# A change to a kernel

A Trainium2 kernel in Tile. Each change is traced through the code before it is run; then its result is given, and at the end why.

## The inputs

From the reference program:

~~~python
D_MODEL = 1024
BATCH = 1
SEQ = 128
DEPTH = 2
DEC_BATCH = 1
DEC_SEQ = 512
PAST_LEN = 128
GRID_W = 64
A_HEADS = 4
A_DH = 64
A_W = A_HEADS * 2 * A_DH
B_HEADS = 8
B_KV = 2
B_DH = 64
B_W = B_HEADS * B_DH
C_GROUPS = 4
C_W = 512
C_GW = C_W // C_GROUPS
POOL_WINDOWS = (2, 4, 8, 16)
A_Q = 2 * A_HEADS * A_DH
A_K = 2 * A_HEADS * A_DH
A_V = A_HEADS * 2 * A_DH
B_Q = B_HEADS * B_DH
B_K = B_KV * B_DH
B_V = B_KV * B_DH
IN_W = A_Q + A_K + A_V + B_Q + B_K + B_V + C_W
D_FF = 2816
Q_BLOCK = 128
ROPE_THETA = 10000.0
ROPE_F = A_DH // 4
EPS = 1e-6
kernel_name = 'hybrid_diffusion_prefix_ctx_step'
_drawn_inputs = setup_inputs
def setup_inputs(seed: int = 0) -> dict:
    key = jax.random.key(seed)
    ks = iter(jax.random.split(key, 48))
    D, L = D_MODEL, DEPTH
    def nrm(shape, scale):
        return scale * jax.random.normal(next(ks), shape, jnp.float32)
    return {
        'x_prompt': nrm((BATCH, SEQ, D), 1.0),
        'x_sample': nrm((DEC_BATCH, DEC_SEQ, D), 1.0),
        'cache_diff_k': nrm((DEC_BATCH, L, PAST_LEN, 2, A_HEADS, A_DH), 1.0),
        'cache_diff_v': nrm((DEC_BATCH, L, PAST_LEN, A_HEADS, 2 * A_DH), 1.0),
        'cache_gqa_k': nrm((DEC_BATCH, L, PAST_LEN, B_KV, B_DH), 1.0),
        'cache_gqa_v': nrm((DEC_BATCH, L, PAST_LEN, B_KV, B_DH), 1.0),
        'c': nrm((DEC_BATCH, D), 1.0),
        'c_ctx': nrm((D,), 1.0),
        'norm1_g': 1.0 + nrm((L, D), 0.1),
        'norm2_g': 1.0 + nrm((L, D), 0.1),
        'w_mod': nrm((L, D, 6 * D), 0.5 * D ** -0.5),
        'b_mod': nrm((L, 6 * D), 0.02),
        'w_in': nrm((L, D, IN_W), D ** -0.5),
        'qn_a': 1.0 + nrm((L, A_DH), 0.1),
        'kn_a': 1.0 + nrm((L, A_DH), 0.1),
        'qn_b': 1.0 + nrm((L, B_DH), 0.1),
        'kn_b': 1.0 + nrm((L, B_DH), 0.1),
        'lam_q1': nrm((L, A_DH), 0.1),
        'lam_k1': nrm((L, A_DH), 0.1),
        'lam_q2': nrm((L, A_DH), 0.1),
        'lam_k2': nrm((L, A_DH), 0.1),
        'subln_g': 1.0 + nrm((L, 2 * A_DH), 0.1),
        'w_pool': nrm((L, C_GROUPS, C_GW, C_GW), C_GW ** -0.5),
        'pool_scale': 1.0 + nrm((L, C_W), 0.1),
        'w_br_a': nrm((L, A_W, D), A_W ** -0.5),
        'w_br_b': nrm((L, B_W, D), B_W ** -0.5),
        'w_br_c': nrm((L, C_W, D), C_W ** -0.5),
        'w_gate': nrm((L, D, 3 * D), D ** -0.5),
        'b_gate': nrm((L, 3 * D), 0.02),
        'w_out': nrm((L, D, D), D ** -0.5),
        'w_up': nrm((L, D, 2 * D_FF), D ** -0.5),
        'conv_w': nrm((L, 3, 2 * D_FF), 3 ** -0.5),
        'conv_b': nrm((L, 2 * D_FF), 0.02),
        'w_down': nrm((L, D_FF, D), D_FF ** -0.5),
    }
def setup_inputs(seed=0):
    import zlib
    import numpy as np
    out = dict(_drawn_inputs(seed))
    spreads = {}
    factors = {'cache_diff_k': 2.849,
     'cache_gqa_k': 8.0,
     'cache_gqa_v': 8.0,
     'qn_a': 6.943,
     'qn_b': 8.0,
     'lam_q1': 8.0,
     'lam_k1': 8.0,
     'lam_q2': 3.58,
     'lam_k2': 8.0,
     'subln_g': 3.492,
     'pool_scale': 2.858,
     'b_gate': 8.0,
     'conv_b': 7.686}
    for name, (base, spread) in spreads.items():
        noise = np.random.default_rng([zlib.crc32(name.encode()), seed]).standard_normal(out[name].shape)
        drawn = base * np.exp(spread * noise) if base else spread * noise
        out[name] = jnp.asarray(drawn.astype(out[name].dtype))
    for name, factor in factors.items():
        out[name] = (out[name] * factor).astype(out[name].dtype)
    return out
~~~

## The kernel

This version passes the check below. Parts that the changes do not touch are left out, as marked.

~~~python
import math
from contextlib import ExitStack
from itertools import chain
import numpy as np
import concourse.bass as bass
import concourse.tile as tile
from concourse import mybir
from concourse._compat import with_exitstack
from concourse.masks import make_identity
F32 = mybir.dt.float32
F32R = mybir.dt.float32r
AF = mybir.ActivationFunctionType
ALU = mybir.AluOpType
AX = mybir.AxisListType
PSUM = bass.MemoryType.PSUM
DRAM = bass.MemoryType.DRAM
P = 128
D = 1024
ND = 8
NP = 128
NS = 512
T = NP + NS
L = 2
F_T = 22
# ... lines 25 to 37 stand in the diff
def _segs(a, b):
    out = []
    if a < NP:
        out.append((a, min(b, NP), 0))
# ... lines 42 to 45 left out
def trunk_kernel(ctx: ExitStack, tc: tile.TileContext, a: dict):
    nc = tc.nc
    dma = nc.sync.dma_start
    vec, act, pool, pe = nc.vector, nc.scalar, nc.gpsimd, nc.tensor
    def tp(name, bufs=1, stack=None, **kw):
        return (stack or ctx).enter_context(
# ... lines 52 to 77 stand in the diff
        dma(v, a["vecs"][l])
# ... lines 79 to 85 stand in the diff
        eng.tensor_tensor(out=lo, in0=x, in1=hi.bitcast(F32), op=ALU.subtract)
    def load_w(src, cols, eng=vec):
        st = wp.tile([P, 1024], F32, tag="st", name="st", bufs=3)
        dma(st[:, :cols], src)
        hi = wp.tile([P, 1024], F32R, tag="wh", name="wh")
        lo = wp.tile([P, 1024], F32R, tag="wl", name="wl")
        split(st[:, :cols], hi[:, :cols], lo[:, :cols], eng)
        return hi, lo
    def mm3(out, sh, sl, mh, ml, start, stop):
        pe.matmul(out, sl, mh, start=start, stop=False)
        pe.matmul(out, sh, ml, start=False, stop=False)
        pe.matmul(out, sh, mh, start=False, stop=stop)
# ... lines 98 to 146 stand in the diff
            out=t, in0=mods[l][:, sc:sc + 8, :], scalar=1.0,
            in1=vecs[l][:, vcol:vcol + 8].unsqueeze(2).to_broadcast([P, 8, 2]), op0=ALU.add, op1=ALU.mult)
        return t
    class Acc:
        def __init__(self, pl, w, eng=pool):
            self.pl, self.w, self.eng, self.acc = pl, w, eng, None
        def add(self, x, last=False):
            sq = self.pl.tile([P, 384], F32, tag="sq", name="sq", bufs=2)
            act.activation(sq[:, :self.w], x, AF.Square)
            if self.acc is None:
                self.acc = self.pl.tile([P, 384], F32, tag="acc", name="acc", bufs=2)
                vec.tensor_copy(self.acc[:, :self.w], sq[:, :self.w])
            else:
                eng = vec if last else self.eng
                eng.tensor_tensor(out=self.acc[:, :self.w], in0=self.acc[:, :self.w], in1=sq[:, :self.w], op=ALU.add)
    def bcast_rstd(pl, sq, w, scale, ps):
        n = (w + P - 1) // P
        st = ps_t.tile([P, 8], F32, tag="p", name="stat")
# ... lines 165 to 170 stand in the diff
        vec.tensor_scalar(out=ms[:, :full], in0=st[:, :full], scalar1=scale, scalar2=EPS, op0=ALU.mult, op1=ALU.add)
        powr(rr[:, :full], ms[:, :full])
        if n > full:
            m = w - full * P
            vec.tensor_scalar(out=ms[:m, full:n], in0=st[:m, full:n], scalar1=scale, scalar2=EPS,
                              op0=ALU.mult, op1=ALU.add)
            pool.tensor_tensor(out=rr[:m, full:n], in0=ms[:m, full:n], in1=mhalf[:m, :1], op=ALU.pow)
        for j in range(n):
            m = min(P, w - j * P)
# ... lines 180 to 209 stand in the diff
            lt = ap.tile([P, 2, 64], F32, tag="sq", name="lt", bufs=4)
            lam2 = small.tile([P, 2], F32, tag="lam2", name="lam2", bufs=1)
            nlam = small.tile([P, 1], F32, tag="nlam", name="nlam", bufs=1)
            vec.tensor_tensor(out=lt[:, 0], in0=rows[:, 4], in1=rows[:, 5], op=ALU.mult)
# ... lines 214 to 219 left out
            for kind in range(2):
                g = small.tile([P, 2, 64], F32, tag=f"gain{kind}", name=f"gain{kind}", bufs=1)
                vec.tensor_scalar_mul(out=g[:, 0], in0=rows[:, 2 * kind], scalar1=0.125)
                vec.tensor_copy(g[:, 1], rows[:, 2 * kind + 1])
                gains.append(g)
            subg = small.tile([P, 1], F32, tag="subg", name="subg", bufs=1)
# ... lines 226 to 233 stand in the diff
                dma(sin, a["sin"])
                vec.tensor_tensor(out=ct, in0=cos.unsqueeze(2).to_broadcast([P, 4, 2, 64]),
                                  in1=g.unsqueeze(1).to_broadcast([P, 4, 2, 64]), op=ALU.mult)
                for h in range(2):
# ... lines 238 to 258 left out
            def unit(kind, idx, tabs, w, out, prefetch):
# ... lines 260 to 298 left out
                for tt in range(5):
# ... lines 300 to 316 left out
                    sq = ap.tile([P, 5, 64], F32, tag="sq", name="sqq", bufs=4)
                    act.activation(sq[:, :nh], qkr, AF.Square)
                    ss = small.tile([P, 8], F32, tag="ss", name="ss")
# ... lines 320 to 325 left out
                    y = ap.tile([P, 5, 64], F32, tag="sq", name="y", bufs=4)
# ... lines 327 to 339 left out
                    else:
                        y2 = ap.tile([P, 5, 64], F32, tag="sq", name="y2", bufs=4)
# ... lines 342 to 351 left out
                        for j in range(2):
                            vec.tensor_tensor(out=dup[:, :nh, j], in0=y[:, :nh],
                                              in1=rr[:, :nh].unsqueeze(2).to_broadcast([P, nh, 64]), op=ALU.mult)
                    late_tr = (dup.rearrange("p h a d -> p h (a d)"), nh, nq, qk, slot)
                transposes(*late_tr)
# ... lines 357 to 370 stand in the diff
                        for j, kk in enumerate((4, 2)):
                            for c in range(2):
                                pe.matmul(ss[:, c, :320], qs, qk[:, kk + i, c * 320:c * 320 + 320],
                                          start=j == 0, stop=j == 1)
                        src, dst = ss[:, :, :320], e.rearrange("p (c n) -> p c n", c=2)
                        vec.tensor_reduce(out=nm[:, i:i + 1], in_=src, axis=AX.XY, op=ALU.max, negate=True)
                    else:
                        for j, kk in enumerate((4, 2)):
                            pe.matmul(ss[:, i, :kn], qs, qk[:, kk + i, k0:k0 + kn], start=j == 0, stop=j == 1)
                        src, dst = ss[:, i, :kn], e[:, :kn]
                        vec.tensor_reduce(out=nm[:, i:i + 1], in_=src, axis=AX.X, op=ALU.max, negate=True)
                    act.activation(dst, src, AF.Exp, bias=nm[:, i:i + 1], accum_out=rs[:, i:i + 1])
                vec.reciprocal(rs, rs)
                vec.tensor_tensor(out=rs[:, 1:2], in0=rs[:, 1:2], in1=nlam, op=ALU.mult)
                vec.tensor_scalar_mul(out=w[:, :kn], in0=w[:, :kn], scalar1=rs[:, 0:1])
                vec.scalar_tensor_tensor(out=w[:, :kn], in0=e1[:, :kn], scalar=rs[:, 1:2], in1=w[:, :kn],
# ... lines 387 to 394 stand in the diff
                    for c in range(2):
                        pe.matmul(ss[:, c, :320], qk[:, h, slot * P:(slot + 1) * P],
                                  qk[:, kk, c * 320:c * 320 + 320], start=j == 0, stop=j == 1)
                vec.tensor_reduce(out=nm[:, 0:1], in_=ss[:, :, :320], axis=AX.XY, op=ALU.max, negate=True)
                act.activation(w.rearrange("p (c n) -> p c n", c=2), ss[:, :, :320], AF.Exp, bias=nm[:, 0:1],
                               accum_out=rs[:, 0:1])
# ... lines 401 to 405 left out
                pl = late.tile([P, 512], F32R, tag="pl", name="pl")
# ... lines 407 to 429 left out
            def tasks_diff(h, qk, vh, vl):
# ... lines 431 to 451 left out
                def x_pair(qp, ws):
# ... lines 453 to 456 left out
                    act.activation(o[:, P + qp * 256:P + (qp + 1) * 256], pv[:, :256], AF.Copy)
                    if qp == 0:
                        return
                    sq = late.tile([P, T], F32, tag="e1", name="sqo", bufs=3)
# ... lines 461 to 467 stand in the diff
                    dma(o_dram[h], o)
                return [(s_ctx, x_ctx)] + [(lambda qp=qp: s_pair(qp), lambda ws, qp=qp: x_pair(qp, ws))
                                           for qp in range(2)]
            def tasks_gqa(gi, qk, v1, v2):
                os = []
                def fold(pv, n, h, dst):
                    tmp = ap.tile([P, 256], F32, tag="fold", name="fold", bufs=1)
                    if h % 2 == 0:
                        act.activation(tmp[:64, :n], pv[64:, :n], AF.Copy)
                        vec.tensor_tensor(out=dst[:64], in0=pv[:64, :n], in1=tmp[:64, :n], op=ALU.add)
                    else:
                        act.activation(tmp[64:, :n], pv[:64, :n], AF.Copy)
# ... lines 480 to 491 stand in the diff
                    w4 = w[:, :512].rearrange("p (h n) -> p h n", h=4)
                    vec.tensor_reduce(out=nm, in_=s4, axis=AX.X, op=ALU.max, negate=True)
                    for h in range(4):
                        act.activation(w4[:, h], s4[:, h], AF.Exp, bias=nm[:, h:h + 1], accum_out=rs[:, h:h + 1])
# ... lines 496 to 541 left out
            def flush():
                while pending:
                    yield from pending.pop()()
# ... lines 545 to 559 left out
            def dense(hi, lo, evac):
                for a0, b0 in CH_A:
                    ps = ps_m.tile([P, 384], F32, tag="mm", name="mmu")
                    for k in range(ND):
                        ks = slice(k * P, (k + 1) * P)
                        mm3(ps[:, :b0 - a0], hi[:, ks], lo[:, ks], hh[:, k, a0:b0], hl[:, k, a0:b0], k == 0, k == 7)
# ... lines 566 to 576 stand in the diff
                for kind, n in items:
                    yield from {"u": in_u, "p": mix, "g": gate}[kind](n)
            def mix(n):
                d = late.tile([P, T], F32, tag="e1", name="d2", bufs=3)
                dma(d, o_dram[8 + n])
                dh = late.tile([P, T], F32R, tag="e1", name="dh", bufs=3)
                dl = late.tile([P, T], F32R, tag="e1", name="dl", bufs=3)
# ... lines 584 to 590 stand in the diff
                    act.activation(o[:, a0:b0], ps[:, :b0 - a0], AF.Copy, scale=vecs[l][:, V_PS + n:V_PS + n + 1])
                    yield 0.45
                dma(o_dram[8 + n], o)
            def in_u(n):
                if True:
                    hi, lo = load_w(a["w_u"][l, n], 1024)
                    wdw = WINDOWS[n]
                    hw = wdw // 2
                    up = late.tile([P, UW], F32, tag="e1", name="up", bufs=3)
# ... lines 600 to 606 left out
                    while step < wdw:
                        nxt = late.tile([P, UW], F32, tag="e1", name="win", bufs=3)
                        m = UW - 2 * step + 1
                        pool.tensor_tensor(out=nxt[:, :m], in0=cur[:, :m], in1=cur[:, step:step + m], op=ALU.add)
                        cur, step = nxt, 2 * step
                    for s0, m in ((U0 - hw, NP), (U1 - hw, NS)):
# ... lines 613 to 625 stand in the diff
                    kind, idx = order[i]
                    u = idx if kind == 0 else 4 + idx
                    weights[i] = [load_w(a["w_unit"][l, u, c], 768) for c in range(4)]
            prefetch(0)
            prev, n_prev, tabs = None, 1.0, {}
            for i, (kind, idx) in enumerate(order):
# ... lines 632 to 635 left out
                items = FILL[i]
                weave(chain(own, fill(items)), 22.0 + 6.5 * len(items), prev, n_prev)
                prev = attend((tasks_diff if kind == 0 else tasks_gqa)(idx, *made))
# ... lines 639 to 647 stand in the diff
            ol = [None] * 4
            def operands():
                for k in range(4):
                    oh[k] = mp.tile([P, T], F32R, tag="oh", name="oh", bufs=4)
                    ol[k] = mp.tile([P, T], F32R, tag="ol", name="ol", bufs=4)
# ... lines 653 to 689 stand in the diff
                                      op=ALU.mult)
                else:
                    vec.tensor_tensor(out=gv, in0=bp[:, :, :320], in1=gv, op=ALU.mult)
                    (pool if bi == 1 else vec).tensor_tensor(out=m32[n], in0=m32[n], in1=gt, op=ALU.add)
        return m32
    def out_phase(l, x, rp, m32, hp, ps_d):
        mh = [hp.tile([P, 8, 320], F32R, tag=f"h{c}", name=f"mh{c}") for c in range(2)]
# ... lines 697 to 710 stand in the diff
                    for k in range(ND):
                        ks = slice(k * P, (k + 1) * P)
                        mm3(ps[:, j, :320], hi[:, ks], lo[:, ks], mh[c][:, k], ml[c][:, k], k == 0, k == 7)
                    for s, e, jj in _segs(a0, b0):
                        vec.scalar_tensor_tensor(out=x[:, n, s:e], in0=ps[:, j, s - a0:e - a0],
                                                 scalar=mods[l][:, 16 + n, jj:jj + 1], in1=x[:, n, s:e],
                                                 op0=ALU.mult, op1=ALU.add)
                    acc.add(x[:, n, a0:b0], n == 7)
            h2h.append(hp.tile([P, 8, 320], F32R, tag=f"h{c}", name=f"h2h{c}"))
# ... lines 720 to 734 stand in the diff
                    mm3(ps[:, c, :320], hi[:, ks], lo[:, ks], h2h[c][:, k], h2l[c][:, k], k == 0, k == 7)
            u = mp.tile([P, T], F32, tag="u", name="u", bufs=2)
            v = mp.tile([P, T], F32, tag="v", name="v", bufs=4)
            cw = [vecs[l][:, V_CW + i * 44 + n:V_CW + i * 44 + n + 1] for i in range(3)]
            act.activation(u.rearrange("p (c n) -> p c n", c=2), ps[:, :, :320], AF.Copy)
            act.activation(v.rearrange("p (c n) -> p c n", c=2), ps[:, :, :320], AF.Identity,
                           bias=vecs[l][:, V_CB + n:V_CB + n + 1], scale=cw[1])
            for s, e in ((0, NP), (NP, T)):
                vec.scalar_tensor_tensor(out=v[:, s + 1:e], in0=u[:, s:e - 1], scalar=cw[0], in1=v[:, s + 1:e],
                                         op0=ALU.mult, op1=ALU.add)
                vec.scalar_tensor_tensor(out=v[:, s:e - 1], in0=u[:, s + 1:e], scalar=cw[2], in1=v[:, s:e - 1],
# ... lines 746 to 751 stand in the diff
        al = mp.tile([P, T], F32R, tag="al", name="al", bufs=8)
        split(va, ah, al)
        return ah, al
# ... lines 755 to 759 left out
    xst = ExitStack()
    xp = tp("xp", 1, xst)
    rp = tp("rp", 2, xst)
    x = xp.tile([P, ND, T], F32, name="x")
    hst = ExitStack()
    hp = tp("h1p", 1, hst, side="right")
    hh = hp.tile([P, ND, T], F32R, name="hh")
# ... lines 767 to 788 stand in the diff
        attention_phase(l, hh, hl)
# ... lines 790 to 803 stand in the diff
            h2h, h2l = out_phase(l, x, rp, m32, hp, ps_d)
# ... lines 805 to 811 stand in the diff
                    for _ in range(3):
                        next(msteps, None)
            for gi, (f0, f1) in enumerate(GROUPS):
                up_to(min(F_T, f1 + 2))
                fs = [ups[f] for f in range(f0, f1)]
                nf = f1 - f0
                last = gi == len(GROUPS) - 1
# ... lines 819 to 825 stand in the diff
                                mm3(ps[:, c, :320], hi[:, ks], lo[:, ks], fs[i][0][:, a0:b0], fs[i][1][:, a0:b0],
                                    i == 0, i == nf - 1)
                        for c, (a0, b0) in enumerate(CH_B):
# ... lines 829 to 831 left out
                if l + 1 < L:
                    hst = ExitStack()
                    hp = tp("h1p", 1, hst, side="right")
                    hh = hp.tile([P, ND, T], F32R, name="hh")
                    hl = hp.tile([P, ND, T], F32R, name="hl")
                    A1 = scale_cols(l + 1, V_N1, 8, "A1")
# ... lines 838 to 844 stand in the diff
                            for i in range(nf):
                                ks = slice(i * P, (i + 1) * P)
                                mm3(ps[:, j, :b0 - a0], hi[:, ks], lo[:, ks], fs[i][0][:, a0:b0],
# ... lines 848 to 858 left out
_OUTS = [
# ... lines 860 to 867 left out
def _constants():
# ... lines 869 to 872 left out
    cos, sin = np.cos(ang), np.sin(ang)
    cos2 = np.concatenate([cos, cos], axis=1)
    sin2 = np.concatenate([-sin, sin], axis=1)
    lay = lambda m: np.ascontiguousarray(m.reshape(4, P, 64).transpose(1, 0, 2)).astype(np.float32)
    edge = np.ones((4, 16), np.float32)
    for g, w in enumerate(WINDOWS):
# ... lines 879 to 896 stand in the diff
        [cols(f["norm1_g"]), cols(f["norm2_g"]), cols(f["b_mod"]), cols(f["b_gate"]),
         cols(f["conv_w"].reshape(L, -1)), cols(f["conv_b"]), cols(f["pool_scale"]), cols(f["subln_g"])], axis=2)
    rows = np.stack([f["qn_a"][:, perm], f["kn_a"][:, perm], f["qn_b"][:, perm], f["kn_b"][:, perm],
                     f["lam_q1"], f["lam_k1"], f["lam_q2"], f["lam_k2"]], axis=1)
    out["rowv"] = np.broadcast_to(rows[:, None], (L, P, 8, 64))
# ... lines 902 to 910 stand in the diff
        c = [256 * aa + h * 64 + perm for aa in range(2)]
        units.append(np.concatenate(c + [512 + v for v in c] + [1024 + h * P + np.arange(P)]))
    for g in range(2):
# ... lines 914 to 920 left out
    br = np.stack([kpn(w, P) for w in brs], axis=1)
# ... lines 922 to 944 left out
    got = {name: r.results[0][f"out_{name}"] for name, _ in _OUTS}
# ... lines 946 to 952 left out
    gv = got["new_gqa_v"][None]
    return tuple(np.ascontiguousarray(v) for v in (y_p, y_s, dk, dv, gk, gv))
~~~

## The check

Each version is built for the chip and then run in the instruction-level simulator with its race detector on. The run must end, and the outputs must be finite and agree with the reference within bounds. A version can fail by a data race, a semaphore race, a deadlock, NaN or inf, wrong values, a read of memory that it has not written, or a refusal by the build. The simulator fills memory that was never written with NaN and refuses most reads of bytes that still belong to an earlier tile. Tile gives a tile its slot at its first write; tiles of one tag take their slots in the order in which the code first writes them, while other ready work may be reordered; a deadlock over slots is found when the kernel is built.

## Change 1, to the kernel above

~~~diff
--- before.py
+++ after.py
@@ -25,13 +25,16 @@
 EPS = 1e-6
 GROUPS = [(0, 6), (6, 12), (12, 17), (17, 22)]
 WINDOWS = (2, 4, 8, 16)
-FILL = [[], [("u", 3)], [("u", 2), ("u", 1), ("u", 0), ("p", 3), ("p", 2)], [("p", 1), ("p", 0), ("g", 0)],
-        [("g", 1)], [("g", 2)], [("g", 3), ("g", 4), ("g", 5)]]
-GATED = sum(kind == "g" for items in FILL for kind, _ in items)
+FILL = [[], [('u', 3), ('u', 2), ('u', 1)], [('u', 0), ('g', 16)], [('g', 17), ('g', 18), ('p', 3), ('p', 2)], [('g', 19), ('p', 1), ('p', 0)], [('g', 20), ('g', 8)], [('g', 9), ('g', 10)]]
+REST = [('g', 11)]
+LOOK = 3
+GATED = [n for items in FILL + [REST] for kind, n in items if kind == "g"]
 PAD = 8
 UW = PAD + NP + PAD + NS + PAD
 U0, U1 = PAD, PAD + NP + PAD
 CH_A = [(0, 384), (384, 640)]
+CH_S = [(0, 128), (128, 384), (384, 640)]
+NPOOL, NST, X1, X2 = (0, 1, 2, 4, 5, 6), 15,6,0
 CH_B = [(0, 320), (320, 640)]
 V_N1, V_N2, V_BM, V_BG, V_CW, V_CB, V_PS, V_SL = 0, 8, 16, 64, 88, 220, 264, 268
 NV = 269
@@ -52,26 +55,19 @@
             tc.tile_pool(name=name, bufs=bufs, reuse_waits="tile", **kw))
     const = tp("const")
     small = tp("small", 2)
-    wp = tp("wp", 6)
+    wp = tp("wp", 5)
     dram = (ctx.enter_context(tc.tile_pool(name="dram", bufs=1, space=DRAM)))
     ps_t = tp("ps_t", 2, space=PSUM)
+    ps_a = tp("ps_a", 1, space=PSUM)
+    ps_b = tp("ps_b", 1, space=PSUM)
     ident = const.tile([P, P], F32, name="ident")
     make_identity(nc, ident)
     ones = const.tile([P, P], F32, name="ones")
     vec.memset(ones, 1.0)
     mhalf = const.tile([P, 8], F32, name="mhalf")
     vec.memset(mhalf, -0.5)
-    sel = const.tile([4, 2], F32, name="sel")
-    dma(sel, a["sel"])
     edge = const.tile([P, 4, 16], F32, name="edge")
     dma(edge, a["edge"])
-    cvec = const.tile([P, 8, 2], F32, name="cvec")
-    dma(cvec, a["cond"])
-    csil = const.tile([P, 8, 2], F32, name="csil")
-    act.activation(csil, cvec, AF.Silu)
-    cst = const.tile([P, 8, 4], F32R, name="cst")
-    vec.tensor_copy(cst[:, :, 0:2], csil)
-    vec.tensor_tensor(out=cst[:, :, 2:4], in0=csil, in1=cst[:, :, 0:2].bitcast(F32), op=ALU.subtract)
     vecs, mods = [], []
     for l in range(L):
         v = const.tile([P, NV], F32, name=f"vecs{l}")
@@ -79,7 +75,8 @@
         vecs.append(v)
         mods.append(const.tile([P, 48, 2], F32, name=f"mod{l}"))
     o_dram = dram.tile([12, P, T], F32, name="o_dram")
-    g_dram = dram.tile([8, P, T], F32, name="g_dram")
+    g_dram = dram.tile([24, P, T], F32, name="g_dram")
+    cs_dram = dram.tile([1, 2, 1024], F32, name="cs_dram")
     x_dram = dram.tile([P, ND, T], F32, name="x_dram")
     def split(x, hi, lo, eng=vec):
         act.activation(hi, x, AF.Copy)
@@ -98,49 +95,31 @@
     def powr(out, x):
         n = x.shape[1]
         pool.tensor_tensor(out=out, in0=x, in1=mhalf[:, :n], op=ALU.pow)
-    def modulation(l, chunks):
-        for n in chunks:
-            ps = ps_t.tile([P, 512], F32, tag="p", name="mod_ps")
-            for q in range(4):
-                hi, lo = load_w(a["w_mod"][n - 2, q], 1024)
-                for kk in range(2):
-                    k = 2 * q + kk
-                    pe.matmul(ps[:4], cst[:, k], hi[:, kk * 512:(kk + 1) * 512], start=k == 0, stop=False)
-                    pe.matmul(ps[:4], cst[:, k], lo[:, kk * 512:(kk + 1) * 512], start=False, stop=k == 7)
-                if q < 3:
-                    yield
-            rows = wp.tile([P, 1024], F32, tag="st", name="rows", bufs=3)[:4, :512]
-            act.activation(rows, ps[:4], AF.Copy)
-            pc = ps_t.tile([P, 8], F32, tag="p", name="mod_pc")
-            for j in range(4):
-                pe.matmul(pc[:, 2 * j:2 * j + 2], rows[:, j * P:(j + 1) * P], sel, start=True, stop=True)
-            vec.tensor_tensor(
-                out=mods[l][:, 4 * n:4 * n + 4, :], in0=pc.rearrange("p (j c) -> p j c", c=2),
-                in1=vecs[l][:, V_BM + 4 * n:V_BM + 4 * n + 4].unsqueeze(2).to_broadcast([P, 4, 2]), op=ALU.add)
-    def mod_steps(l, groups, rp):
+    after = [None]
+    def paced(dst, src):
+        if after[0] is not None:
+            pool.tensor_copy(dst[:, 0:1], after[0])
+        dma(dst, src)
+    def mod_steps(l, groups, rp, cs, nst=2, npr=1, on_pool=range(8)):
         for g in groups:
-            accs = [rp.tile([P, 1024], F32, tag="ma", name=f"ma{j}", bufs=2) for j in range(2)]
-            for k in range(ND):
-                st = rp.tile([P, 1024], F32, tag="stm", name="stm", bufs=2)
-                dma(st, a["w_modk"][l, g, k])
-                for j, eng in ((1, vec), (0, pool)):
-                    if k == 0:
-                        eng.tensor_scalar_mul(out=accs[j], in0=st, scalar1=csil[:, k, j:j + 1])
-                    elif j == 1:
-                        vec.scalar_tensor_tensor(out=accs[j], in0=st, scalar=csil[:, k, j:j + 1], in1=accs[j],
-                                                 op0=ALU.mult, op1=ALU.add)
+            got = small.tile([P, 8, 2], F32, tag="got", name="got")
+            for m in range(8):
+                st = rp.tile([P, 1024], F32, tag="stm", name="stm", bufs=nst)
+                paced(st, a["w_mod"][l, 8 * g + m])
+                for j in range(2):
+                    col = got[:, m, j:j + 1]
+                    if j == 0 and m in on_pool:
+                        pr = rp.tile([P, 1024], F32, tag="pr", name="pr", bufs=npr)
+                        pool.tensor_tensor(out=pr, in0=st, in1=cs[:, j], op=ALU.mult)
+                        act.activation(pr, pr, AF.Copy, accum_out=col)
                     else:
-                        act.mul(st, st, csil[:, k, j:j + 1])
-                        pool.tensor_tensor(out=accs[j], in0=accs[j], in1=st, op=ALU.add)
+                        junk = rp.tile([P, 1024], mybir.dt.bfloat16, tag="junk", name="junk", bufs=1)
+                        vec.scalar_tensor_tensor(out=junk, in0=st, scalar=1.0, in1=cs[:, j], op0=ALU.mult,
+                                                 op1=ALU.mult, accum_out=col)
+                if m == 7:
+                    bm = vecs[l][:, V_BM + 8 * g:V_BM + 8 * g + 8].unsqueeze(2).to_broadcast([P, 8, 2])
+                    vec.tensor_tensor(out=mods[l][:, 8 * g:8 * g + 8], in0=got, in1=bm, op=ALU.add)
                 yield
-            pc = ps_t.tile([P, 8, 2], F32, tag="p", name="mod_pc")
-            for j in range(2):
-                for m in range(8):
-                    pe.matmul(pc[:, m, j:j + 1], accs[j][:, m * P:(m + 1) * P], ones[:, 0:1], start=True, stop=True)
-            vec.tensor_tensor(
-                out=mods[l][:, 8 * g:8 * g + 8, :], in0=pc,
-                in1=vecs[l][:, V_BM + 8 * g:V_BM + 8 * g + 8].unsqueeze(2).to_broadcast([P, 8, 2]), op=ALU.add)
-            yield
     def scale_cols(l, vcol, sc, name):
         t = small.tile([P, 8, 2], F32, tag=name, name=name, bufs=1)
         vec.scalar_tensor_tensor(
@@ -165,6 +144,9 @@
         for j in range(n):
             m = min(P, w - j * P)
             pe.matmul(st[:m, j:j + 1], sq[:, j * P:j * P + m], ones[:, 0:1], start=True, stop=True)
+        rstd_bcast(pl, st, w, scale, ps)
+    def rstd_bcast(pl, st, w, scale, ps):
+        n = (w + P - 1) // P
         ms = small.tile([P, 8], F32, tag="ms", name="ms")
         rr = small.tile([P, 8], F32, tag="rr", name="rr")
         full = w // P
@@ -180,30 +162,39 @@
             dg = pl.tile([P, P], F32, tag="dg", name="dg", bufs=2)
             vec.tensor_scalar_mul(out=dg[:m, :m], in0=ident[:m, :m], scalar1=rr[:m, j:j + 1])
             pe.matmul(ps[:, j * P:j * P + m], ones[:m, :], dg[:m, :m], start=True, stop=True)
-    def modulate(pl, x, bc, A, B, k, a0, b0, hi, lo):
-        w = b0 - a0
-        t = pl.tile([P, 384], F32, tag="ht", name="ht", bufs=2)
+    def modulate(pl, x, bc, A, B, a0, b0, hi, lo):
         for s, e, j in _segs(a0, b0):
-            vec.scalar_tensor_tensor(out=t[:, s - a0:e - a0], in0=x[:, k, s:e], scalar=A[:, k, j:j + 1],
-                                     in1=bc[:, s - a0:e - a0], op0=ALU.mult, op1=ALU.mult)
-            act.activation(hi[:, s - a0:e - a0], t[:, s - a0:e - a0], AF.Identity, bias=B[:, k, j:j + 1])
-            vec.scalar_tensor_tensor(out=lo[:, s - a0:e - a0], in0=t[:, s - a0:e - a0], scalar=B[:, k, j:j + 1],
-                                     in1=hi[:, s - a0:e - a0].bitcast(F32), op0=ALU.add, op1=ALU.subtract)
+            r = slice(s - a0, e - a0)
+            for k in range(ND):
+                t = pl.tile([P, 384], F32, tag="ht", name="ht", bufs=2)[:, :e - s]
+                vec.scalar_tensor_tensor(out=t, in0=x[:, k, s:e], scalar=A[:, k, j:j + 1], in1=bc[:, r],
+                                         op0=ALU.mult, op1=ALU.mult)
+                act.activation(hi[:, k, r], t, AF.Identity, bias=B[:, k, j:j + 1])
+                vec.scalar_tensor_tensor(out=lo[:, k, r], in0=t, scalar=B[:, k, j:j + 1],
+                                         in1=hi[:, k, r].bitcast(F32), op0=ALU.add, op1=ALU.subtract)
+    turn = [0]
+    class Wide:
+        def __init__(self, pools):
+            self.pools = pools
+        def tile(self, name, last=True):
+            turn[0] += 1
+            if not last and turn[0] % len(self.pools) == len(self.pools) - 1:
+                turn[0] += 1
+            return self.pools[turn[0] % len(self.pools)].tile([P, 2, 512], F32, tag="d", name=name)
     def open_dense(stack):
-        return tp("ps_d", 3, stack, space=PSUM)
+        return Wide([ps_a, ps_b, tp("ps_c", 1, stack, space=PSUM)])
     def rms1_chunk(l, c, rp, x, hh, hl, ps_d, acc, A):
         a0, b0 = CH_A[c]
         bc = ps_t.tile([P, 512], F32, tag="p", name="bc1")
         bcast_rstd(rp, acc.acc, b0 - a0, 1.0 / D, bc)
         B = mods[l][:, 0:8, :]
-        for k in range(ND):
-            modulate(rp, x, bc, A, B, k, a0, b0, hh[:, k, a0:b0], hl[:, k, a0:b0])
+        modulate(rp, x, bc, A, B, a0, b0, hh[:, :, a0:b0], hl[:, :, a0:b0])
     def attention_phase(l, hh, hl):
         lam_init = 0.8 - 0.6 * math.exp(-0.3 * l)
         with ExitStack() as st:
             late = tp("late", 2, st)
             ap = tp("att", 2, st)
-            ps_s = tp("ps_s", 2, st, space=PSUM)
+            ps_s = Wide([ps_a, ps_b])
             ps_m = tp("ps_m", 1, st, space=PSUM)
             rows = ap.tile([P, 8, 64], F32, tag="dup", name="rowv")
             dma(rows, a["rowv"][l])
@@ -226,8 +217,8 @@
             vec.tensor_scalar_mul(out=subg, in0=vecs[l][:, V_SL:V_SL + 1], scalar1=1.0 - lam_init)
             def tables(kind):
                 g = gains[kind]
-                ct = ap.tile([P, 4, 2, 64], F32, tag="ct", name="ct", bufs=1)
-                sn = ap.tile([P, 4, 2, 64], F32, tag="sn", name="sn", bufs=1)
+                ct = ap.tile([P, 4, 2, 64], F32, tag="ct", name="ct", bufs=2)
+                sn = ap.tile([P, 4, 2, 64], F32, tag="sn", name="sn", bufs=2)
                 cos = ap.tile([P, 4, 64], F32, tag="sq", name="cos", bufs=4)
                 sin = ap.tile([P, 4, 64], F32, tag="sq", name="sin", bufs=4)
                 dma(cos, a["cos"])
@@ -357,14 +348,14 @@
                 yield 0.5
             def softmax_diff(qk, slot, k0, kn):
                 two = kn > 512
-                ss = ps_s.tile([P, 2, 512], F32, tag="s", name="sc")
-                w = late.tile([P, T], F32, tag="w", name="w", bufs=4)
+                ss = ps_s.tile("sc")
+                w = late.tile([P, T], F32, tag="w", name="w", bufs=5)
                 e1 = late.tile([P, T], F32, tag="e1", name="e1", bufs=3)
                 nm = small.tile([P, 2], F32, tag="nm", name="nm", bufs=4)
                 rs = small.tile([P, 2], F32, tag="rs", name="rs", bufs=4)
                 for i in range(2):
                     if two and i:
-                        ss = ps_s.tile([P, 2, 512], F32, tag="s", name="sc")
+                        ss = ps_s.tile("sc")
                     e = w if i == 0 else e1
                     qs = qk[:, i, slot * P:(slot + 1) * P]
                     if two:
@@ -387,8 +378,8 @@
                                          op0=ALU.mult, op1=ALU.add)
                 return w
             def softmax_gqa(qk, h, slot):
-                ss = ps_s.tile([P, 2, 512], F32, tag="s", name="sc")
-                w = late.tile([P, T], F32, tag="w", name="w", bufs=4)
+                ss = ps_s.tile("sc")
+                w = late.tile([P, T], F32, tag="w", name="w", bufs=5)
                 nm = small.tile([P, 2], F32, tag="nm", name="nm", bufs=4)
                 rs = small.tile([P, 2], F32, tag="rs", name="rs", bufs=4)
                 for j, kk in enumerate((5, 4)):
@@ -461,7 +452,7 @@
                     act.activation(sq, o, AF.Square)
                     for a0, b0 in ((0, 512), (512, 640)):
                         bc = ps_m.tile([P, 512], F32, tag="pv", name="bco")
-                        bcast_rstd(ap, sq[:, a0:b0], b0 - a0, 1.0 / P, bc)
+                        bcast_rstd(late, sq[:, a0:b0], b0 - a0, 1.0 / P, bc)
                         vec.scalar_tensor_tensor(out=o[:, a0:b0], in0=o[:, a0:b0], scalar=subg,
                                                  in1=bc[:, :b0 - a0], op0=ALU.mult, op1=ALU.mult)
                         yield 1.0
@@ -480,12 +471,12 @@
                         vec.tensor_tensor(out=dst[64:], in0=pv[64:, :n], in1=tmp[64:, :n], op=ALU.add)
                 def s_ctx():
                     os.extend(late.tile([P, T], F32, tag="o", name=f"ob{j}") for j in range(2))
-                    ss = ps_s.tile([P, 2, 512], F32, tag="s", name="sc")
+                    ss = ps_s.tile("sc")
                     for h in range(4):
                         for j, kk in enumerate((5, 4)):
                             pe.matmul(ss[:, 0, h * P:(h + 1) * P], qk[:, h, 640:768], qk[:, kk, 640:768],
                                       start=j == 0, stop=j == 1)
-                    w = late.tile([P, T], F32, tag="w", name="w", bufs=4)
+                    w = late.tile([P, T], F32, tag="w", name="w", bufs=5)
                     nm = small.tile([P, 4], F32, tag="nmp", name="nmp")
                     rs = small.tile([P, 4], F32, tag="rsp", name="rsp")
                     s4 = ss[:, 0].rearrange("p (h n) -> p h n", h=4)
@@ -566,11 +557,11 @@
                         yield 0.41
                     evac(ps, a0, b0)
             def gate(n):
-                hi, lo = load_w(a["w_gate"][l, 16 + n], 1024)
-                z = late.tile([P, T], F32, tag="o", name="z")
+                hi, lo = load_w(a["w_gate"][l, n], 1024)
+                z = late.tile([P, T], F32, tag="f", name="z", bufs=1)
                 def evac(ps, a0, b0):
                     act.activation(z[:, a0:b0], ps[:, :b0 - a0], AF.Identity,
-                                   bias=vecs[l][:, V_BG + 16 + n:V_BG + 17 + n])
+                                   bias=vecs[l][:, V_BG + n:V_BG + n + 1])
                 yield from dense(hi, lo, evac)
                 dma(g_dram[n], z)
             def fill(items):
@@ -584,7 +575,7 @@
                 split(d, dh, dl)
                 hi, lo = load_w(a["w_pool"][l][:, n * P:(n + 1) * P], P)
                 yield 0.1
-                o = late.tile([P, T], F32, tag="o", name="oc")
+                o = late.tile([P, T], F32, tag="f", name="oc", bufs=1)
                 for a0, b0 in CH_A:
                     ps = ps_m.tile([P, 384], F32, tag="mm", name="poolp")
                     mm3(ps[:, :b0 - a0], hi[:, :P], lo[:, :P], dh[:, a0:b0], dl[:, a0:b0], True, True)
@@ -613,13 +604,13 @@
                         for ss, es in ((s0, 0), (s0 + m - 8, 8)):
                             vec.tensor_tensor(out=cur[:, ss:ss + 8], in0=cur[:, ss:ss + 8],
                                               in1=edge[:, n, es:es + 8], op=ALU.mult)
-                    d = late.tile([P, T], F32, tag="o", name="d")
+                    d = late.tile([P, T], F32, tag="f", name="d", bufs=1)
                     for ub, o0, m in ((U0, 0, NP), (U1, NP, NS)):
                         vec.scalar_tensor_tensor(out=d[:, o0:o0 + m], in0=cur[:, ub - hw:ub - hw + m],
                                                  scalar=1.0 / wdw, in1=up[:, ub:ub + m],
                                                  op0=ALU.mult, op1=ALU.subtract)
                     dma(o_dram[8 + n], d)
-            order = [(1, 0), (1, 1), (0, 0), (0, 1), (0, 2), (0, 3)]
+            order = [(1, 0), (0, 0), (1, 1), (0, 1), (0, 2), (0, 3)]
             weights = {}
             def prefetch(i):
                 if i < len(order):
@@ -639,9 +630,9 @@
                 n_prev = 11.0 if kind == 0 else 27.0
             items = FILL[len(order)]
             weave(fill(items), 6.5 * len(items), prev, n_prev)
-            for _ in flush():
+            for _ in chain(flush(), fill(REST)):
                 pass
-    def merge_phase(l, x, rp, hh, hl, mp, ps_d, msteps):
+    def merge_phase(l, x, cs, hh, hl, mp, ps_d, msteps):
         m32 = [None] * 8
         for bi, br in enumerate((2, 1, 0)):
             oh = [None] * 4
@@ -653,37 +644,51 @@
                     st = mp.tile([P, T], F32, tag="so", name="so", bufs=3)
                     dma(st, o_dram[4 * br + k])
                     split(st, oh[k], ol[k])
-            wb = None
-            for n in range(8):
-                early = br == 2 and n < GATED
-                if n % 2 == 0:
+            def gate(n, early0=False):
+                gt = mp.tile([P, T], F32, tag="gt", name="gt", bufs=4)
+                if br * 8 + n in GATED:
+                    dma(gt, g_dram[br * 8 + n])
+                    act.activation(gt, gt, AF.Sigmoid)
+                    return gt
+                gh, gl = load_w(a["w_gate"][l, br * 8 + n], 1024)
+                gp = ps_d.tile("gp", bi > 0 or not early0)
+                for k in range(ND):
+                    ks = slice(k * P, (k + 1) * P)
+                    for c, (a0, b0) in enumerate(CH_B):
+                        mm3(gp[:, c, :320], gh[:, ks], gl[:, ks], hh[:, k, a0:b0], hl[:, k, a0:b0],
+                            k == 0, k == 7)
+                act.activation(gt.rearrange("p (c n) -> p c n", c=2), gp[:, :, :320], AF.Sigmoid,
+                               bias=vecs[l][:, V_BG + br * 8 + n:V_BG + br * 8 + n + 1])
+                return gt
+            order = list(range(7, -1, -1) if br == 2 else range(8))
+            wb, gts = None, {}
+            for i, n in enumerate(order):
+                early = br * 8 + n in GATED
+                for m in order[i:i + (LOOK if br == 2 and i == 0 else 2)]:
+                    if m not in gts:
+                        gts[m] = gate(m, i == 0)
+                gt = gts[n]
+                gv = gt.rearrange("p (c n) -> p c n", c=2)
+                if i % 2 == 0:
                     wb = load_w(a["w_br"][l, br, n // 2], 1024)
-                gt = mp.tile([P, T], F32, tag="gt", name="gt", bufs=3)
-                gv = gt.rearrange("p (c n) -> p c n", c=2)
-                if early:
-                    dma(gt, g_dram[n])
-                    act.activation(gt, gt, AF.Sigmoid)
-                else:
-                    gh, gl = load_w(a["w_gate"][l, br * 8 + n], 1024)
-                    gp = ps_d.tile([P, 2, 512], F32, tag="d", name="gp")
-                    for k in range(ND):
-                        ks = slice(k * P, (k + 1) * P)
-                        for c, (a0, b0) in enumerate(CH_B):
-                            mm3(gp[:, c, :320], gh[:, ks], gl[:, ks], hh[:, k, a0:b0], hl[:, k, a0:b0],
-                                k == 0, k == 7)
-                    act.activation(gv, gp[:, :, :320], AF.Sigmoid,
-                                   bias=vecs[l][:, V_BG + br * 8 + n:V_BG + br * 8 + n + 1])
-                if n == 0:
+                if i == 0:
                     operands()
-                bp = ps_d.tile([P, 2, 512], F32, tag="d", name="bp")
+                bp = ps_d.tile("bp")
                 for k in range(4):
                     ks = slice(((n % 2) * 4 + k) * P, ((n % 2) * 4 + k + 1) * P)
                     for c, (a0, b0) in enumerate(CH_B):
                         mm3(bp[:, c, :320], wb[0][:, ks], wb[1][:, ks], oh[k][:, a0:b0], ol[k][:, a0:b0],
                             k == 0, k == 3)
-                if msteps and not early:
-                    next(msteps, None)
-                    next(msteps, None)
+                after[0] = gt[:, 0:1]
+                if bi > 0:
+                    if bi == 1:
+                        if l + 1 < L and n == 0:
+                            paced(cs[:, 0], cs_dram[:, 0].to_broadcast([P, 1024]))
+                            paced(cs[:, 1], cs_dram[:, 1].to_broadcast([P, 1024]))
+                        paced(x[:, n], (a["x"] if l == 0 else x_dram)[:, n])
+                    if bi == 1 or n < 4:
+                        next(msteps, None)
+                        next(msteps, None)
                 if bi == 0:
                     m32[n] = mp.tile([P, T], F32, tag="m32", name="m32", bufs=8)
                     vec.tensor_tensor(out=m32[n].rearrange("p (c n) -> p c n", c=2), in0=bp[:, :, :320], in1=gv,
@@ -697,14 +702,14 @@
         ml = [hp.tile([P, 8, 320], F32R, tag=f"l{c}", name=f"ml{c}") for c in range(2)]
         for c, (a0, b0) in enumerate(CH_B):
             for n in range(8):
-                split(m32[n][:, a0:b0], mh[c][:, n], ml[c][:, n])
+                split(m32[n][:, a0:b0], mh[c][:, n], ml[c][:, n], (vec, pool)[c])
         A2 = scale_cols(l, V_N2, 32, "A2")
         B2 = mods[l][:, 24:32, :]
         h2h, h2l = [], []
         for c, (a0, b0) in enumerate(CH_B):
             acc = Acc(rp, 320)
             for n0 in range(0, 8, 2):
-                ps = ps_d.tile([P, 2, 512], F32, tag="d", name="wo")
+                ps = ps_d.tile("wo")
                 for j in range(2):
                     n = n0 + j
                     hi, lo = load_w(a["w_out"][l, n], 1024)
@@ -720,15 +725,14 @@
             h2l.append(hp.tile([P, 8, 320], F32R, tag=f"l{c}", name=f"h2l{c}"))
             bc = ps_t.tile([P, 512], F32, tag="p", name="bc2")
             bcast_rstd(rp, acc.acc, 320, 1.0 / D, bc)
-            for k in range(ND):
-                modulate(rp, x, bc, A2, B2, k, a0, b0, h2h[c][:, k], h2l[c][:, k])
+            modulate(rp, x, bc, A2, B2, a0, b0, h2h[c], h2l[c])
         return h2h, h2l
     def mlp_up(l, f, h2h, h2l, mp, ps_d):
         vs = []
         for part in range(2):
             n = part * F_T + f
             hi, lo = load_w(a["w_up"][l, n], 1024)
-            ps = ps_d.tile([P, 2, 512], F32, tag="d", name="up")
+            ps = ps_d.tile("up")
             for c in range(2):
                 for k in range(ND):
                     ks = slice(k * P, (k + 1) * P)
@@ -746,6 +750,7 @@
                                          op0=ALU.mult, op1=ALU.add)
             vs.append(v)
         va, vg = vs
+        after[0] = vg[:, 0:1]
         act.activation(va, va, AF.Silu)
         vec.tensor_tensor(out=va, in0=va, in1=vg, op=ALU.mult)
         ah = mp.tile([P, T], F32R, tag="ah", name="ah", bufs=8)
@@ -767,22 +772,55 @@
     hl = hp.tile([P, ND, T], F32R, name="hl")
     dst = ExitStack()
     ps_d = open_dense(dst)
-    scales, shifts = modulation(0, (2, 3)), mod_steps(0, (0,), rp)
-    accs, bcs = [], []
-    for i in range(9):
-        if i in (2, 4):
-            a0, b0 = CH_A[i // 2 - 1]
-            dma(x[:, :, a0:b0], a["x"][:, :, a0:b0])
-        next(scales, None)
-        next(shifts, None)
-    for a0, b0 in CH_A:
-        acc = Acc(rp, b0 - a0, pool if a0 else vec)
+    sst = ExitStack()
+    sp = tp("start", 1, sst)
+    cs = sp.tile([P, 2, 1024], F32, tag="cs", name="cs", bufs=1)
+    dma(cs[:, 0], a["cond"][:, 0].to_broadcast([P, 1024]))
+    row = sp.tile([1, 1024], F32, tag="pr", name="row", bufs=2)
+    dma(row, a["cond"][:, 1])
+    act.activation(cs[:, 0], cs[:, 0], AF.Silu)
+    act.activation(row, row, AF.Silu)
+    for c in range(2):
+        ps = ps_d.tile("csp")
+        cw = slice(c * 512, (c + 1) * 512)
+        pe.matmul(ps[:, 0], ones[:1, :], row[:, cw], start=True, stop=True)
+        act.activation(cs[:, 1, cw], ps[:, 0], AF.Copy)
+    dma(cs_dram, cs[0:1])
+    msteps = mod_steps(0, (1, 0), sp, cs, NST, 2, NPOOL)
+    def rstd0(a0, b0):
+        st = ps_t.tile([P, 8], F32, tag="p", name="stat")
+        for j in range((b0 - a0) // P):
+            xt = x[:, :, a0 + j * P:a0 + (j + 1) * P]
+            sq = sp.tile([P, ND, P], F32, tag="sq", name="sq8", bufs=1)
+            dma(xt, a["x"][:, :, a0 + j * P:a0 + (j + 1) * P])
+            act.activation(sq, xt, AF.Square)
+            for k in range(ND):
+                pe.matmul(st[:, j:j + 1], sq[:, k], ones[:, 0:1], start=k == 0, stop=k == ND - 1)
+        bc = ps_t.tile([P, 512], F32, tag="p", name="bc0")
+        rstd_bcast(rp, st, b0 - a0, 1.0 / D, bc)
+        return bc
+    def h0(a0, b0):
         for k in range(ND):
-            acc.add(x[:, k, a0:b0])
-        accs.append(acc)
+            t = rp.tile([P, 384], F32, tag="ht", name="ht", bufs=2)[:, :b0 - a0]
+            xs, hi = x[:, k, a0:b0], hh[:, k, a0:b0]
+            act.activation(hi, xs, AF.Identity, bias=mods[0][:, k, 0:1], scale=A1[:, k, 0:1])
+            vec.tensor_scalar(out=t, in0=xs, scalar1=A1[:, k, 0:1], scalar2=mods[0][:, k, 0:1],
+                              op0=ALU.mult, op1=ALU.add)
+            vec.tensor_tensor(out=hl[:, k, a0:b0], in0=t, in1=hi.bitcast(F32), op=ALU.subtract)
+    for i in range(18):
+        if i == X1:
+            bc = rstd0(0, P)
+            vec.tensor_tensor(out=x[:, :, 0:P], in0=x[:, :, 0:P],
+                              in1=bc[:, :P].unsqueeze(1).to_broadcast([P, ND, P]), op=ALU.mult)
+        next(msteps, None)
     A1 = scale_cols(0, V_N1, 8, "A1")
-    for c in range(2):
-        rms1_chunk(0, c, rp, x, hh, hl, ps_d, accs[c], A1)
+    bc = rstd0(*CH_S[1]) if X2 else None
+    h0(0, P)
+    for a0, b0 in CH_S[1:]:
+        bc = bc or rstd0(a0, b0)
+        modulate(rp, x, bc, A1, mods[0][:, 0:8], a0, b0, hh[:, :, a0:b0], hl[:, :, a0:b0])
+        bc = None
+    sst.close()
     for l in range(L):
         dst.close()
         xst.close()
@@ -790,14 +828,17 @@
         xst = ExitStack()
         xp = tp("xp", 1, xst)
         rp = tp("rp", 2, xst)
+        modp = tp("modp", 1, xst)
         x = xp.tile([P, ND, T], F32, name="x")
         dst = ExitStack()
         ps_d = open_dense(dst)
         with ExitStack() as ms:
             mp = tp("mg", 1, ms)
-            for c, (a0, b0) in enumerate(CH_B):
-                dma(x[:, :, a0:b0], (a["x"] if l == 0 else x_dram)[:, :, a0:b0])
-            m32 = merge_phase(l, x, rp, hh, hl, mp, ps_d, mod_steps(0, range(2, 6), rp) if l == 0 else None)
+            msteps = iter(())
+            if l + 1 < L:
+                cs = modp.tile([P, 2, 1024], F32, tag="cs", name="cs", bufs=1)
+                msteps = mod_steps(0, range(2, 6), modp, cs)
+            m32 = merge_phase(l, x, cs, hh, hl, mp, ps_d, msteps)
             hst.close()
             hst = ExitStack()
             hp = tp("h2p", 1, hst, side="right")
@@ -805,7 +846,8 @@
         with ExitStack() as ms:
             mp = tp("mlp", 1, ms)
             ups = {}
-            msteps = mod_steps(l + 1, range(6), rp) if l + 1 < L else iter(())
+            if l + 1 < L:
+                msteps = chain(msteps, mod_steps(l + 1, range(6), modp, cs))
             def up_to(f):
                 for i in range(len(ups), f):
                     ups[i] = mlp_up(l, i, h2h, h2l, mp, ps_d)
@@ -819,7 +861,7 @@
                 if not last:
                     for n in range(8):
                         hi, lo = load_w(a["w_down"][l, n, :, f0 * P:f1 * P], nf * P)
-                        ps = ps_d.tile([P, 2, 512], F32, tag="d", name="dn")
+                        ps = ps_d.tile("dn")
                         for c, (a0, b0) in enumerate(CH_B):
                             for i in range(nf):
                                 ks = slice(i * P, (i + 1) * P)
@@ -838,7 +880,7 @@
                 for c, (a0, b0) in enumerate(CH_A):
                     acc = Acc(rp, b0 - a0)
                     for n0 in range(0, 8, 2):
-                        ps = ps_d.tile([P, 2, 512], F32, tag="d", name="dl")
+                        ps = ps_d.tile("dl")
                         for j in range(2):
                             n = n0 + j
                             hi, lo = load_w(a["w_down"][l, n, :, f0 * P:f1 * P], nf * P)
@@ -879,18 +921,15 @@
         for i in range(8):
             edge[g, i] = w / min(w, i + w // 2)
             edge[g, 8 + i] = w / min(w, 8 - i + w // 2)
-    sel = np.zeros((4, 2), np.float32)
-    for i in range(4):
-        sel[i, i % 2] = 1.0
-    return {"cos": lay(cos2), "sin": lay(sin2), "edge": np.ascontiguousarray(np.broadcast_to(edge, (P, 4, 16))),
-            "sel": sel}
+    return {"cos": lay(cos2), "sin": lay(sin2), "edge": np.ascontiguousarray(np.broadcast_to(edge, (P, 4, 16)))}
 def _layout(i):
     f = {k: np.asarray(v) for k, v in i.items()}
     perm = _perm()
     out = _constants()
     x = np.concatenate([f["x_prompt"][0], f["x_sample"][0]], axis=0)
     out["x"] = x.T.reshape(ND, P, T).transpose(1, 0, 2)
-    out["cond"] = np.stack([f["c_ctx"], f["c"][0]], axis=-1).reshape(ND, P, 2).transpose(1, 0, 2)
+    cond = np.stack([f["c_ctx"], f["c"][0]])
+    out["cond"] = cond[None]
     def cols(v):
         return v.reshape(v.shape[0], -1, P).transpose(0, 2, 1)
     out["vecs"] = np.concatenate(
@@ -902,9 +941,7 @@
     def kpn(w, n):
         l, k, m = w.shape
         return w.reshape(l, k // P, P, m // n, n).transpose(0, 3, 2, 1, 4).reshape(l, m // n, P, -1)
-    w_mod = f["w_mod"][0, :, 1024:2048].reshape(4, 2, P, 2, 512).transpose(3, 0, 2, 1, 4)
-    out["w_mod"] = w_mod.reshape(2, 4, P, 1024)
-    out["w_modk"] = f["w_mod"].reshape(L, ND, P, 6, 1024).transpose(0, 3, 1, 2, 4)
+    out["w_mod"] = f["w_mod"].transpose(0, 2, 1).reshape(L, 48, P, D)
     w_in = f["w_in"]
     units = []
     for h in range(4):
~~~

### Trace

1. Hunks in order.
- Constants: new `FILL`, `REST`, `LOOK`, `GATED` as a list, `CH_S`, `NST` 15, `X1` 6, `X2` 0.
- Pools: `wp` 6 to 5; permanent PSUM pools `ps_a`, `ps_b`; `sel`, `cvec`, `csil`, `cst` removed.
- `g_dram` 24 rows; new `cs_dram`.
- `modulation` removed; `paced`, `after`; `mod_steps` uses row products with `accum_out` (tags `got`, `stm`, `pr`, `junk`).
- `rstd_bcast` split off; `modulate` loops k inside; `Wide` rotates PSUM pools, tag `d`.
- Attention: `ct`/`sn` bufs 2, `w` bufs 5, `dg` in `late`, tag `f` for `z`, `oc`, `d`; new `order`; `fill(REST)`.
- Merge: gate lookahead, `gt` bufs 4, reversed order for br 2, paced loads of `cs` and `x`.
- `out_phase`, MLP: `split` on `pool`, `ps_d.tile`, `after[0] = vg[:, 0:1]`.
- Start: pool `start`, `cs`, `rstd0`, `h0`; pool `modp`.
- Host: `cond`, `w_mod` layouts.

2. PSUM banks. `ps_t` 2, `ps_a` 2, `ps_b` 2. Dense phases add `ps_c` 2: 8. Attention adds `ps_m` with tags `mm` and `pv`, 2 banks, after `dst.close()`: 8. Both fit.

3. SBUF at the start, KiB per partition. `const`: about 4.3. `wp`: `st` 3×4, `wh` and `wl` 5×4 each: 52. `x` 20. `hh`, `hl` 40. `start`: `cs` 8, `pr` 8, `stm` 15×4 = 60, `junk` 2, `sq` 4: 82. `rp`: `ht` 3, `dg` 1; with `sq` and `acc`, if the later layer-1 use counted, that is a different `rp`. `small` about 2. Total about 204 against about 208 usable by the Trainium skill page "SBUF — State Buffer". In bytes: const 512+512+32+256+2×1088+2×384 = 4256; wp 53248; x 20480; h 40960; start 83968; rp 4096; sum 207008. The limit of about 212,800 leaves about 5,800 bytes for `small`, whose printed tags are two 512-byte gains and small columns. It fits on the printed tags.

4. SBUF in attention and merge. Attention gains `ct`, `sn` +4, `w` +2.5, `f` +2.5, and loses 8 from `wp`: +1 net; the total cannot be formed from the printed lines. Merge: const and small 6, wp 52, h 40, x 20, `modp` (`cs` 8, `stm` 8, `pr` 4, `junk` 2) 22, `mg` (`oh`, `ol` 20, `so` 7.5, `gt` 10, `m32` 20) 57.5, `rp` 10: about 207.5. The old version held `ma` 8 and `stm` 8 in `rp`, `wp` 60, `gt` 7.5: change is +22 −16 −8 +2.5 = +0.5, less the removed constants. In bytes: 4256+53248+40960+20480+22528+58880+10240 = 210592, leaving about 2,200 for `small`. Gains 1024, and 14 column tags at 32 or 64 bytes with their bufs: `got` 128, `ms`, `rr`, `ss`, `nm`, `rs` 64 to 128 each, roughly 1000. The fit is within a few hundred bytes and some tags are left out; this stays an open risk, not a finding.

5. Modulation values. `w_mod` transposed is [L, 6144, 1024], reshaped to [L, 48, 128, 1024]: block 8g+m, partition p is output column (8g+m)·128+p, free axis the input. Summing against `cs[:, j]` gives `mods[:, 8g+m, j]`. `cs[:, 0]` is silu of `c_ctx` broadcast; `cs[:, 1]` is ones[1,128]ᵀ·row. j=0 is the prompt, as `_segs` uses. `got` has all 16 columns written before `m == 7` adds the bias. `dma(cs_dram, cs[0:1])` follows both halves.

6. Step counts. Start: groups (1, 0) give 16 steps within 18 trips; `A1` reads blocks 8:16, shifts 0:8. Merge l=0: bi 1 gives 16 steps, bi 2 with n<4 gives 8: 24 steps, groups 2, 3, 4. `out_phase` reads blocks 16+n, 24:32, 32:40: exactly those. Group 5 joins the chain: 8+48 = 56 steps; `up_to` gives 3 per f, 66 in all. The first call `up_to(8)` gives 24, so group 5 precedes the first down projection; 56 is reached at f=18, before `A1` of layer 1.

7. Is `cs` in `modp` written before use? At bi 1, n=0 both `paced(cs...)` precede the first `next(msteps)`. `x[:, n]` is loaded for all 8 n at bi 1 in both layers, and first read in `out_phase`. In-place scaling of `x[:, :, 0:P]` at the start is undone by that reload from `a["x"]`.

8. Is `after[0]` ever stale? At the start it is None. In merge it is set to `gt` before any `paced` call of that trip, and `gt` is read again afterwards. At l=1 `msteps` is empty. In the MLP each `next` follows `mlp_up`, which sets it to the written `vg`. Operands are SBUF on `pool`, legal. The copy into `dst[:, 0:1]` is overwritten by the DMA, a write-after-write Tile tracks.

9. Fill order. u3, u2, u1, u0 write `o_dram[8+n]` before p3, p2, p1, p0 read. Tag `f`, one slot: each of `d`, `z`, `oc` is written then stored before the next item; fills run serially. `GATED` is 16–20 and 8–11, all written with bias to `g_dram[n]` and read at `br*8+n`. `order` puts kind 0 between kind-1 units, so both tables live: bufs 2 covers that.

10. Merge slots. br 2 order 7..0: i=0 builds gates 7, 6, 5; i=1 none; i=2 gate 4. At most 3 `gt` live of 4. `wb` is loaded at i=0 with n=7: block 3, slice (n%2)·4 = 4; i=1 n=6 uses offset 0 of block 3. Weights: gates 7, 6, 5, `wb` take 4 of 5 slots and gate weights are freed by their own matmuls. For br 0, `wb` spans two trips with one gate load between. Each `gp` is consumed by its Sigmoid, each `bp` by the multiply in its trip, so single-slot rotation has no cycle.

11. `Wide` in attention. `turn % 2` alternates; each `ss` is read by reduce and Exp in the same function, the first before the second is taken. With `last=False` and three pools, index 2 skips to 0.

12. `rstd0`. Column groups in `st` run j by j, each closed before the next `start`; the Trainium skill page "PSUM — Partial Sum Buffer" states that a start clears bits, not data, so finished columns persist. `ps_t` slots: `st`, `bc`, then the next `st` waits on the earlier `st`, already read. With `X2` 0, `bc` is None and `rstd0` runs for (128,384) and (384,640). `h0` equals x·rstd·A+B. `row` shares tag `pr` and is released after two matmuls.

13. New operand: `junk` in bf16 with `accum_out=col`. The accumulator goes to `got`, F32; only the discarded product is bf16. Whether the builder's low-precision check objects is not decidable from the printed lines.

14. No certain fault appears. Remaining risks are refusals: merge space of step 4, then the bf16 output of step 13. The riskiest access is the read of `cs` in `modp`, closed by `paced(cs[:, 0], cs_dram[:, 0]...)` at bi 1, n=0. The forecast is a pass.

Verdict before the run: it passes the check (chance of passing: 62 in 100).

### Result

The version passed the check.

## Why change 1 passed

A near version read memory that it had not written, or went out of bounds:

~~~text
RuntimeError: Attempt to read data for sbuf tensor mod0_88 (id: 11) accessed memory that's uninitialized
~~~

From that version to this one (the hunks that bear on the fault; 5 others are left out):

~~~diff
--- before.py
+++ after.py
@@ -116,8 +117,8 @@
                         vec.scalar_tensor_tensor(out=junk, in0=st, scalar=1.0, in1=cs[:, j], op0=ALU.mult,
                                                  op1=ALU.mult, accum_out=col)
+                if m == 7:
+                    bm = vecs[l][:, V_BM + 8 * g:V_BM + 8 * g + 8].unsqueeze(2).to_broadcast([P, 8, 2])
+                    vec.tensor_tensor(out=mods[l][:, 8 * g:8 * g + 8], in0=got, in1=bm, op=ALU.add)
                 yield
-            vec.tensor_tensor(out=mods[l][:, 8 * g:8 * g + 8], in0=got,
-                              in1=vecs[l][:, V_BM + 8 * g:V_BM + 8 * g + 8].unsqueeze(2).to_broadcast([P, 8, 2]),
-                              op=ALU.add)
     def scale_cols(l, vcol, sc, name):
         t = small.tile([P, 8, 2], F32, tag=name, name=name, bufs=1)
~~~

The tightest place is the hand-driven generator `mod_steps` in the layer-0 merge. It is advanced by two `next(msteps, None)` per trip under `if bi == 1 or n < 4`. That gives 8×2 + 4×2 = 24 calls, exactly groups 2, 3 and 4 of `range(2, 6)`, with no spare call. `out_phase` then runs `scale_cols(l, V_N2, 32, "A2")`, which reads `mods[0][:, 32:40]`, group 4.

The rule comes from the code: a generator emits only what stands before the `yield` at which it stops. Here the add into `mods[l][:, 8 * g:8 * g + 8]` sits under `if m == 7:` ahead of `yield`. Call 24 therefore emits the write of group 4 before the read.

The near version placed that add after the loop, behind the eighth `yield`. Groups 2 and 3 were written at calls 9 and 17. Group 4 needed call 25, which comes only in the MLP's `up_to`. The message names `mod0_88` as read uninitialized, but gives neither columns nor reader; the reader is likely the `A2` instruction, which stands in both versions. The other two uses had slack under the late add: the start needs 17 calls of 18, and the MLP 57 of 66.

On a chip. No chip run of this version is shown, and a pass in the simulator leaves that open.

The trace in hindsight. Step 6 decided it, counting 24 calls for groups 2, 3 and 4. It did not say that this count has no slack and holds only because the `m == 7` add precedes `yield`; step 5 mentioned the add without its position. Step 14 named the `cs` read as riskiest, while the near run points to `mods[0]`. The byte sums 207008 and 210592 recount correctly. The pass settles both open doubts: the merge space fits and the build accepts the bf16 `junk`. The size of `small` in steps 3 and 4 was a guess. The `ps_m` tags in step 2 and the serial fills in step 9 rested partly on left-out lines.

To carry over. When a change alters a generator that is advanced by counted `next` calls, count the calls up to each consumer. Then check on which side of the last `yield` reached the final write stands.
